# A change to a kernel

A Trainium2 kernel in raw Bass. Each change is traced through the code before it is run; then its result is given, and at the end why.

## The inputs

From the reference program:

~~~python
D_MODEL = 2048
BATCH = 1
SEQ = 1024
DEPTH = 1
FOX_HEADS = 8
FOX_HEAD_DIM = 128
FOX_WIDTH = FOX_HEADS * FOX_HEAD_DIM
SWA_Q_HEADS = 16
SWA_KV_HEADS = 4
SWA_HEAD_DIM = 64
SWA_GROUP = SWA_Q_HEADS // SWA_KV_HEADS
SWA_WIDTH = SWA_Q_HEADS * SWA_HEAD_DIM
SWA_KV_WIDTH = SWA_KV_HEADS * SWA_HEAD_DIM
WINDOW = 128
Q_BLOCK = 128
LN_EPS = 1e-5
NEG_INF = -1e30
DEEPNORM_ALPHA = (2.0 * DEPTH) ** 0.25
DEEPNORM_BETA = (8.0 * DEPTH) ** -0.25
_SPLIT_SIZES = (FOX_WIDTH, FOX_WIDTH, FOX_WIDTH, FOX_HEADS,
                SWA_WIDTH, SWA_KV_WIDTH, SWA_KV_WIDTH,
                FOX_WIDTH, SWA_WIDTH,
                D_MODEL, D_MODEL)
IN_WIDTH = sum(_SPLIT_SIZES)
SPLIT_IDX = tuple(int(v) for v in np.cumsum(_SPLIT_SIZES)[:-1])
kernel_name = "hybrid_fox_swa_gated_deepnorm_adaln"
_drawn_inputs = setup_inputs
def setup_inputs(seed: int = 0) -> dict:
    key = jax.random.key(seed)
    ks = jax.random.split(key, 13)
    f32 = jnp.float32
    nrm = lambda k, shape, s: jax.random.normal(k, shape, f32) * s
    x = nrm(ks[0], (BATCH, SEQ, D_MODEL), 1.0)
    c = nrm(ks[1], (BATCH, D_MODEL), 1.0)
    w_ada = nrm(ks[2], (DEPTH, D_MODEL, 3 * D_MODEL), 0.5 * D_MODEL ** -0.5)
    b_ada = nrm(ks[3], (DEPTH, 3 * D_MODEL), 0.02)
    w_in = nrm(ks[4], (DEPTH, D_MODEL, IN_WIDTH), D_MODEL ** -0.5)
    b_f = jnp.linspace(2.0, 7.0, FOX_HEADS, dtype=f32)[None, :] + nrm(ks[5], (DEPTH, FOX_HEADS), 0.1)
    attn_sinks = nrm(ks[6], (DEPTH, SWA_Q_HEADS), 1.0)
    w_br_fox = nrm(ks[7], (DEPTH, FOX_WIDTH, D_MODEL), DEEPNORM_BETA * FOX_WIDTH ** -0.5)
    w_br_swa = nrm(ks[8], (DEPTH, SWA_WIDTH, D_MODEL), DEEPNORM_BETA * SWA_WIDTH ** -0.5)
    w_out = nrm(ks[9], (DEPTH, D_MODEL, D_MODEL), DEEPNORM_BETA * D_MODEL ** -0.5)
    ln_g = 1.0 + nrm(ks[10], (DEPTH, D_MODEL), 0.02)
    ln_b = nrm(ks[11], (DEPTH, D_MODEL), 0.02)
    return {"x": x, "c": c, "w_ada": w_ada, "b_ada": b_ada, "w_in": w_in, "b_f": b_f,
            "attn_sinks": attn_sinks, "w_br_fox": w_br_fox, "w_br_swa": w_br_swa,
            "w_out": w_out, "ln_g": ln_g, "ln_b": ln_b}
def setup_inputs(seed=0):
    import zlib
    import numpy as np
    out = dict(_drawn_inputs(seed))
    spreads = {}
    factors = {'b_ada': 8.0, 'b_f': 29.96, 'attn_sinks': 24.304, 'ln_g': 8.201, 'ln_b': 8.327}
    for name, (base, spread) in spreads.items():
        noise = np.random.default_rng([zlib.crc32(name.encode()), seed]).standard_normal(out[name].shape)
        drawn = base * np.exp(spread * noise) if base else spread * noise
        out[name] = __import__('jax').numpy.asarray(drawn.astype(out[name].dtype))
    for name, factor in factors.items():
        out[name] = (out[name] * factor).astype(out[name].dtype)
    return out
~~~

## The kernel

This version passes the check below. Parts that the changes do not touch are left out, as marked.

~~~python
from contextlib import ExitStack
import concourse.bass as bass
from concourse import mybir
F32 = mybir.dt.float32
F32R = mybir.dt.float32r
ALU = mybir.AluOpType
ACT = mybir.ActivationFunctionType
AX = mybir.AxisListType
ds = bass.ds
P = 128
D = 2048
SEQ = 1024
HALF = 512
KD = D // P
FOX_HEADS = 8
# ... lines 16 to 27 left out
B_SQ = B_FV + FOX_WIDTH // P
# ... lines 29 to 37 left out
LO_SLOT = (1, 0, 6, 4, 5, 3, 2)
# ... lines 39 to 42 left out
QKV = B_G // 2
FOX_IN = B_SQ // 2
Q_SWA = 2 * QKV
Q_FOX = QKV + GROUPS
BG_COLS = (D // 2, D + D // 2, 2 * D, 2 * D + D // 2)
# ... lines 48 to 54 left out
SWA_AT = (8, 58, 72, 108, 126)
SWA_AFTER = ((0, 1, 4, 5, 6, 9, 9, 10), (10, 11, 15, 15, 16, 19, 20, 21))
OG_ORDER = [*range(8, KD), *range(8)]
OG_GROUPS = [(0, 2), (2, 4), (4, 8), (8, 12), (12, 16)]
TAIL = 2
class Steps:
    def __init__(self, eng, sem, total=0):
        self.eng, self.sem, self.total, self.base, self.n = eng, sem, total, 0, 0
    def enter(self, before=0):
# ... lines 64 to 67 left out
    def __call__(self, ins):
        self.n += 1
        ins.then_inc(self.sem, 1)
        self.eng.wait_ge(self.sem, self.base + self.n)
def build(nc, x, c, w_ada, b_ada, w_in, b_f, attn_sinks, w_br_fox, w_br_swa, w_out, ln_g, ln_b, out):
    x2 = x.rearrange("a (t p) d -> p (a t) d", p=P)
    out2 = out.rearrange("a (t p) d -> p (a t) d", p=P)
    ada_v = w_ada.rearrange("a (p k) n -> p (a k) n", p=P)
# ... lines 76 to 87 left out
    with ctx:
# ... lines 89 to 92 left out
        def sb(name, shape, dt=F32, scope=ctx):
            return scope.enter_context(nc.sbuf_tensor(name, shape, dt))
# ... lines 95 to 104 left out
        def load_chunk(sp, n, slot, source, first=False):
# ... lines 106 to 114 left out
        def split_lo(dve, n, slot):
            dve.wait_ge(chunk_hi, n + 1)
            nc.vector.tensor_tensor(w_lo[:, slot, :], w_raw[:, slot, :], w_hi[:, slot, :].bitcast(F32),
                                    ALU.subtract).then_inc(chunk_lo, 1)
        def load_og(sp, q):
            n0, n1 = OG_GROUPS[q]
# ... lines 121 to 125 left out
        main = ExitStack()
        with main:
# ... lines 128 to 142 left out
            with ExitStack() as x_scope:
                x_t = sb("x_t", [P, 4, D], F32, x_scope)
                ada_ring = sb("ada_ring", [P, 3, 4, 2, 2 * P], F32, x_scope)
            b_hi = sb("b_hi", [P, 7, 4, HALF], F32R, main)
# ... lines 147 to 149 left out
            with ExitStack() as raw_scope:
                b_raw = sb("b_raw", [P, 7, 4, HALF], F32, raw_scope)
            b_lo = sb("b_lo", [P, 7, 4, HALF], F32R, main)
            w_sum = sb("w_sum", [P, 4, HALF], F32, main)
            ctile = sb("ctile", [P, 2, SEQ], F32, main)
            w_hi4 = sb("w_hi4", [P, HALF], F32R, main)
            w_lo4 = sb("w_lo4", [P, HALF], F32R, main)
            ident = sb("ident", [P, P], F32, main)
            ident_r = sb("ident_r", [P, P], F32R, main)
            mask_r = sb("mask_r", [P, P], F32R, main)
            cum_k = sb("cum_k", [P, SEQ], F32R, main)
            head_sel = sb("head_sel", [P, FOX_HEADS], F32, main)
            c_sb = sb("c_sb", [P, KD + 1], F32, main)
# ... lines 163 to 168 stand in the diff
            row_sum = sb("row_sum", [P, 4], F32, main)
            row_inv = sb("row_inv", [P, 4], F32, main)
            sink_exp = sb("sink_exp", [P, 4], F32, main)
            with ExitStack() as s0:
                h_raw = sb("h_raw", [P, 4, 4, HALF], F32, s0)
                with ExitStack() as s00:
                    ada_acc = sb("ada_acc", [P, 2, HALF], F32, s00)
                    ada_row = sb("ada_row", [1, 2, HALF], F32, s00)
                    ada_rows = sb("ada_rows", [2 * KD, P], F32, s00)
                    bn = sb("bn", [P, 4, 4, 6], F32, s00)
# ... lines 179 to 185 stand in the diff
                with ExitStack() as s02:
                    t1_raw = sb("t1_raw", [P, 4, HALF], F32, s02)
            with ExitStack() as s1:
                fg = [sb(f"fg{i}", [FOX_HEADS, SEQ], F32, s1) for i in range(5)]
            with ExitStack() as s2:
# ... lines 191 to 202 left out
                sp_w = sb("sp_w", [P, 4, 2, P], F32, s2)
# ... lines 204 to 206 left out
            with ExitStack() as s3:
                fq_raw = sb("fq_raw", [P, 2, P], F32, s3)
                fv_raw = sb("fv_raw", [P, SEQ], F32, s3)
                fp_w = sb("fp_w", [P, 8, P], F32, s3)
# ... lines 211 to 221 left out
            x_loaded = [sem(f"x_loaded_{slot}") for slot in range(4)]
            x_var = sem("x_var")
            x_std = sem("x_std")
            x_scaled = sem("x_scaled")
            x_normed = sem("x_normed")
            x_turned = sem("x_turned")
# ... lines 228 to 238 left out
            ada_read = sem("ada_read")
# ... lines 240 to 245 left out
            b1_hi = sem("b1_hi")
            b1_lo = sem("b1_lo")
# ... lines 248 to 253 left out
            bg_loaded = [sem("bg_loaded_0"), sem("bg_loaded_1")]
            bg_added = sem("bg_added")
# ... lines 256 to 273 left out
            consts = sem("consts")
# ... lines 275 to 291 left out
            inv_ready = sem("inv_ready")
            norm_ready = sem("norm_ready")
# ... lines 294 to 330 left out
            def factor(k):
                if k in SUMS:
                    return w_sum[:, SUMS[k], :].rearrange("p (j n) -> p j n", j=4)
                return (in_block(0, 1), in_block(0, 0), in_block(1, 1))[k]
            def column(g, fox):
                return 2 * P * g + (0 if fox else FOX_HEADS)
            def ada_slot(slot):
# ... lines 338 to 343 stand in the diff
                return proj_d[ds(dst + row, 1), :, half * HALF:(half + 1) * HALF].rearrange("a p t -> p (a t)")
            def tile_done(eng, q, n):
                eng.wait_ge(n1_ready if n in (2, 4) else n0_ready, 2 * q + (1 if n in (1, 2) else 2))
            @block.sync
            def _(sp):
                def load_ada(r):
                    p, slot = r // 4, r % 4
                    if p:
                        if slot < 2:
                            sp.wait_ge(ada_summed, 2 * (p - 1) + slot + 1)
                        else:
                            sp.wait_ge(ada_multiplied, 2 * (p - 1) + slot - 1)
                    for s in range(2):
                        sp.dma_start(ada_slot(slot)[:, :, s, :],
                                     ada_v[:, 4 * slot:4 * slot + 4, s * D + 2 * P * p:s * D + 2 * P * (p + 1)]
# ... lines 359 to 383 stand in the diff
                    sp.dma_start(tile_of(2 * g, n), tiles[n]).then_inc(stored[n], 16)
                def store_group(q, g):
                    for n in TILES:
                        store(q, n, g)
                def save(n):
                    sp.dma_start(b_d[ds(n, 1), :, :].rearrange("a p t -> p (a t)"),
                                 b_hi[:, ds(n, 1), :, :].rearrange("p a j t -> p (a j t)").bitcast(F32)
                                 ).then_inc(b_saved, 16)
# ... lines 392 to 435 stand in the diff
                    t0 = n * P
                    for r in (slice(0, SWA_D), slice(SWA_D, P)):
# ... lines 438 to 445 left out
                load_in(Q_SWA, column(QKV, False), 1)
# ... lines 447 to 513 left out
                def head_in(h, last=False):
                    first = isinstance(h, int) and h == 0
# ... lines 516 to 540 left out
            def _(pool):
# ... lines 542 to 563 left out
                nc.gpsimd.memset(cum_k[:].bitcast(F32), 0.0).then_inc(consts, 1)
# ... lines 565 to 575 left out
                def gate_out(part):
                    pool.wait_ge(fl_loaded, 48)
                    pool.wait_ge(gate_row_ready, part + 1)
# ... lines 579 to 594 left out
                pool.dma_start(sinks[:], attn_sinks.broadcast_to([P, SWA_HEADS])).then_inc(small_loaded, 16)
# ... lines 596 to 600 left out
                nc.gpsimd.affine_select(out=dist[:, 0, :], in_=dist[:, 0, :], compare_op=ALU.is_gt, fill=FAR,
                                        base=0, pattern=[[1, P]], channel_multiplier=-1).then_inc(consts, 1)
# ... lines 603 to 607 left out
                with pool.Fori(Q_FOX, LAST) as q:
# ... lines 609 to 612 left out
            def _(act):
                def x_root(t):
                    act.wait_ge(x_var, t + 1)
# ... lines 616 to 622 stand in the diff
                        slot = n % 2 + 2 * (t // 4)
                        act.wait_ge(x_turned, 4 * t + (n + 1))
                        nc.scalar.copy((b_raw if n < 2 else h_raw)[:, slot, :, t % 4 * P:(t % 4 + 1) * P],
                                       (sP if n < 2 else tP)[:, n % 2, :].rearrange("p (j t) -> p j t", j=4)
                                       ).then_inc(xt_copied, 1)
                def weight_high(q, k):
# ... lines 629 to 632 left out
                    if not (isinstance(q, int) and q == 0 and k < 5):
# ... lines 634 to 676 left out
                for p in range(4):
# ... lines 678 to 681 left out
                    act.wait_ge(ada_read, p + 1)
# ... lines 683 to 688 left out
                    for k in range(4):
                        if k >= 2:
                            act.wait_ge(t_sums, 4 * p + (5 - k if k == 2 else 1))
                        nc.scalar.copy(b_hi[:, k, p, :], b_raw[:, LO_SLOT[k], p, :]).then_inc(b1_hi, 1)
# ... lines 693 to 698 left out
                for k in range(4, 7):
                    nc.scalar.copy(b_hi[:, k], b_raw[:, LO_SLOT[k]]).then_inc(b1_hi, 1)
                def group(q, r):
                    for k in range(7):
                        after(q, r, k)
# ... lines 704 to 710 left out
                for k in range(7):
                    after(16, 1, k)
                    for j in ((2 * k, 2 * k + 1) if k < 2 else (k + 2,) if k < 6 else ()):
                        pair = h_raw[:, j % 2:j % 2 + 3:2, j // 2, :]
                        nc.scalar.activation(pair, pair, ACT.Identity, bias=ada_s[:, 8 + j, 0:1],
                                             scale=ada_s[:, 8 + j, 1:2]).then_inc(mod2_ready, 1)
                fresh = {0: h_raw[:, 1], 1: h_raw[:, 0], 2: h_raw[:, 1], 3: t1_raw[:], 4: h_raw[:, 0], 5: h_raw[:, 3],
                         6: h_raw[:, 2]}
                def renew(k):
# ... lines 720 to 724 left out
                    nc.scalar.copy(b_hi[:, k], fresh[k]).then_inc(b2_hi, 1)
# ... lines 726 to 733 left out
                nc.scalar.copy(fg[1][:], sP[32:32 + FOX_HEADS, :, :].rearrange("p a t -> p (a t)")).then_inc(fl_low, 1)
# ... lines 735 to 740 left out
                act.wait_ge(consts, 1)
                nc.scalar.activation(cum_k[0:FOX_HEADS, :], fg[4][:], ACT.Copy, scale=-1.0).then_inc(cum_hi, 1)
# ... lines 743 to 750 left out
                def again(k):
                    act.wait_ge(b3_loaded[k % 2], 16 * (k // 2 + 1))
                    nc.scalar.copy(b_hi[:, k], b_lo[:, LO_SLOT[k]].bitcast(F32)).then_inc(b2_hi, 1)
                def unit(g, m, par, last=False):
                    u = 8 * g + 2 * m + par
                    q = 3 * m + (Q_SWA + 12 * g)
                    def passed(lo, hi):
                        for n in range(lo, hi):
                            after(q + n // 7, n // 7, n % 7)
                            if last and n >= 16:
                                again(n - 16)
# ... lines 762 to 764 left out
                    def exponentials(e):
                        act.wait_ge(max_ready, 2 * u + (e + 1))
                        for i in range(4):
# ... lines 768 to 778 stand in the diff
                            nc.scalar.copy(spT_hi[:, k, :], tP[:, k, :]).then_inc(s_pt_hi, 1)
                    def half_out(e):
                        act.wait_ge(s_pv, 2 * u + (e + 1))
                        if e == 0:
                            act.wait_ge(s_stored, 16 * u + 1)
                        nc.scalar.copy(so_st[:, e, :], oP[SWA_D:P, :]).then_inc(s_half, 1)
# ... lines 785 to 799 stand in the diff
                    if not last:
                        high_parts(1 - par, 4 * g + m + (par + 1), u + 1)
                    passed(at[6], at[7])
# ... lines 803 to 806 left out
                act.wait_ge(consts, 2)
# ... lines 808 to 821 left out
                def head(h, last=False):
                    q = 3 * h + Q_FOX
                    first = isinstance(h, int) and h == 0
                    def q_high(i):
                        act.wait_ge(f_q_loaded[i % 2], 64 * h + 16 * (i // 2 + 1))
                        act.wait_ge(f_qk, 8 * h + i + 1)
                        nc.scalar.activation(fq_hi[:], fq_raw[:, i % 2, :], ACT.Copy,
                                             scale=float(P) ** -0.5).then_inc(f_q_hi, 1)
                    def exponentials(i):
                        act.wait_ge(max_ready, 32 + 8 * h + (i + 1))
# ... lines 832 to 841 stand in the diff
                            act.wait_ge(f_turned, 12 * h + TURNS[i] + k + 2)
                            nc.scalar.copy(fpT[:, 4 * k:4 * k + n, i % 2, 0, :],
# ... lines 844 to 854 left out
                    for k in range(2):
                        ins = nc.scalar.copy(fv_hi[:, 4 * k:4 * k + 4, :],
                                             tP[:, k, :].rearrange("p (j t) -> p j t", j=4))
                    ins.then_inc(f_vt_hi, 1)
                    act.wait_ge(f_k_loaded, 16 * h + 16)
                    nc.scalar.copy(fk_hi[:], fk_raw).then_inc(f_k_hi, 1)
                    for n in range(2):
                        if first:
# ... lines 863 to 866 left out
                        after(q, 0, n)
                    for i in range(8):
# ... lines 869 to 875 stand in the diff
                            half_out(i - 1)
                        turned_high(i)
# ... lines 878 to 884 left out
                with act.Fori(1, FOX_HEADS - 1) as h:
                    head(h)
                head(FOX_HEADS - 1, last=True)
            @block.vector
            def _(dve):
                own = Steps(dve, dve_step)
                nc.vector.memset(c_sb[:, KD:KD + 1], 1.0).then_inc(c_one, 1)
                def x_stat(t):
                    dve.wait_ge(x_loaded[t % 4], 16 * (t // 4 + 1))
# ... lines 894 to 900 stand in the diff
                                            ).then_inc(x_var, 1)
                def x_scale(t):
                    dve.wait_ge(x_std, t + 1)
                    var, std, inv, scale, bias = [sm[:, t % 4, n:n + 1] for n in range(5)]
                    own(nc.vector.reciprocal(inv, std))
                    own(nc.vector.tensor_tensor(scale, inv, inv, ALU.mult))
                    own(nc.vector.tensor_tensor(scale, scale, var, ALU.mult))
                    own(nc.vector.tensor_scalar(scale, scale, -0.5, 1.5, ALU.mult, ALU.add))
                    own(nc.vector.tensor_tensor(scale, scale, inv, ALU.mult))
                    nc.vector.scalar_tensor_tensor(out=bias, in0=mv[:, t % 4, 0:1], scalar=-1.0, in1=scale,
                                                   op0=ALU.mult, op1=ALU.mult).then_inc(x_scaled, 1)
                def ada_sum(p):
                    a = ada_acc[:, p % 2, :]
                    if p >= 2:
                        dve.wait_ge(ada_done, p - 1)
                    for slot in range(2):
                        dve.wait_ge(ada_loaded[slot], 32 * (p + 1))
                        for k in range(4):
                            w = ada_slot(slot)[:, k].rearrange("p s n -> p (s n)")
                            col = c_sb[:, 4 * slot + k:4 * slot + k + 1]
                            if slot == 0 and k == 0:
                                ins = nc.vector.tensor_scalar(a, w, col, None, ALU.mult)
                            else:
                                ins = nc.vector.scalar_tensor_tensor(out=a, in0=w, scalar=col, in1=a,
                                                                     op0=ALU.mult, op1=ALU.add)
                            if k < 3:
                                own(ins)
                        ins.then_inc(ada_summed, 1)
                        if slot == 0:
                            dve.wait_ge(ada_summed, 2 * p + 1)
                def ada_take(p):
                    dve.wait_ge(ada_turned, p + 1)
                    c0 = 2 * KD + 4 * (p % 2)
                    nc.vector.tensor_tensor(ada_s[:, 2 * p:2 * p + 2, :],
                                            pD[:, c0:c0 + 4].rearrange("p (s j) -> p j s", s=2),
                                            ada_b[:, :, 2 * p:2 * p + 2].rearrange("p s j -> p j s"),
                                            ALU.add).then_inc(ada_read, 1)
                def b_sums(p):
                    dve.wait_ge(mod_ready, 2 * p + 2)
                    for n, (dst, a, b) in enumerate(((4, 2, 0), (5, 3, 4), (6, 1, 5), (2, 3, 2))):
                        if n in (1, 2):
                            dve.wait_ge(t_sums, 4 * p + n)
                        nc.vector.tensor_tensor(b_raw[:, dst, p, :], b_raw[:, a, p, :], b_raw[:, b, p, :],
                                                ALU.subtract).then_inc(t_sums, 1)
                    dve.wait_ge(t_sums, 4 * p + 4)
                def b_low(p):
                    for k in range(4):
                        dve.wait_ge(b1_hi, 4 * p + k + 1)
                        nc.vector.tensor_tensor(b_lo[:, LO_SLOT[k], p, :], b_raw[:, LO_SLOT[k], p, :],
                                                b_hi[:, k, p, :].bitcast(F32), ALU.subtract).then_inc(b1_lo, 1)
                def weight_sums(q, which):
                    dve.wait_ge(in_loaded, 16 * q + 16)
                    for n in which:
                        if n in (1, 2):
                            dve.wait_ge(in_sums, 4 * q + n)
                        a, b, op = ((in_block(1, 0), in_block(1, 1), ALU.add),
                                    (factor(3), in_block(0, 0), ALU.subtract),
                                    (in_block(0, 1), factor(4), ALU.subtract),
                                    (in_block(0, 0), in_block(1, 0), ALU.subtract))[n]
                        dst = w_sum[:, n, :].rearrange("p (j n) -> p j n", j=4)
                        nc.vector.tensor_tensor(dst, a, b, op).then_inc(in_sums, 1)
                def weight_low(q, k):
                    dve.wait_ge(in_hi, 7 * q + ORDER[k])
                    nc.vector.tensor_tensor(ring(k, True), factor(k), ring(k, False).bitcast(F32), ALU.subtract
                                            ).then_inc(in_lo, 1)
# ... lines 966 to 989 left out
                def bg_step(q, e, part):
                    dve.wait_ge(bg_loaded[e], 16 * q + 16)
                    dve.wait_ge(bg_added, 2 * q + (e + part + 1))
                    nc.vector.scalar_tensor_tensor(out=bg_acc[:], in0=bg_raw[:, e, :],
                                                   scalar=c_sb[:, ds(2 * q + (e - 16 * part), 1)], in1=bg_acc[:],
                                                   op0=ALU.mult, op1=ALU.add).then_inc(bg_added, 1)
                def bg_take(part):
                    dve.wait_ge(bg_summed, part + 1)
                    if part < 2:
                        nc.vector.tensor_tensor(ada_s[:, 8:KD, part:part + 1].rearrange("p j s -> p (j s)"),
                                                oP[:, 0:8], ada_b[:, part, 8:KD], ALU.add).then_inc(bg_taken, 1)
# ... lines 1001 to 1003 left out
                def bg_zero():
                    nc.vector.memset(bg_acc[:], 0.0).then_inc(bg_added, 1)
                def group(q, r, part=None, pair=None):
                    for k in range(7):
                        after(q, r, k)
                        if part is not None and k in (0, 3):
                            bg_step(q if pair is None else pair, k // 3, part)
# ... lines 1011 to 1018 left out
                dve.wait_ge(ada_b_ready, 1)
                for t in range(8):
# ... lines 1021 to 1054 stand in the diff
                for q in range(6, 9):
                    if q == 8:
                        bg_take(0)
                        bg_zero()
                    group(q, q % 3, q // 8)
                with dve.Fori(3, 5) as n:
                    for r in range(3):
                        group(3 * n + r, r, 1)
                group(15, 0, 1)
                bg_take(1)
                group(16, 1)
# ... lines 1066 to 1082 left out
                dve.wait_ge(bg_added, 34)
# ... lines 1084 to 1121 left out
                nc.vector.tensor_tensor_scan(acc, t, a, 0.0, ALU.mult, ALU.add).then_inc(cum_done, 1)
# ... lines 1123 to 1126 left out
                nc.vector.scalar_tensor_tensor(out=cum_k[32:32 + FOX_HEADS, :], in0=acc, scalar=-1.0,
                                               in1=cum_k[0:FOX_HEADS, :].bitcast(F32), op0=ALU.mult,
                                               op1=ALU.subtract).then_inc(cum_ready, 1)
# ... lines 1130 to 1141 left out
                dve.wait_ge(consts, 2)
# ... lines 1143 to 1152 left out
                def low_parts(slot, u):
# ... lines 1154 to 1158 left out
                    nc.vector.tensor_tensor(sk_lo[:, slot], sk_raw[:], sk_hi[:, slot].bitcast(F32),
                                            ALU.subtract).then_inc(s_prep, 1)
                def unit(g, m, par, last=False):
                    u = 8 * g + 2 * m + par
                    q = 3 * m + (Q_SWA + 12 * g)
                    def passed(lo, hi):
                        for n in range(lo, hi):
                            after(q + n // 7, n // 7, n % 7)
                            if last and n >= 16:
                                again(n - 16)
                    dve.wait_ge(s_vt_hi, u + 1)
                    nc.vector.tensor_tensor(sv[:, par, :, 1, :], tP[:, 0, 0:P].rearrange("p (e d) -> p e d", e=2),
                                            sv[:, par, :, 0, :].bitcast(F32), ALU.subtract).then_inc(s_v, 1)
                    def biased(e):
# ... lines 1173 to 1175 left out
                        for k in range(2):
                            now = k == par
                            if par == 0 and not now:
                                ins = nc.vector.scalar_tensor_tensor(
                                    out=sp_w[:, :, k, :], in0=sc[:, :, k, :], scalar=no_prev[:, ds(m, 1)],
                                    in1=s_bias[:, e, :, 0, :], op0=ALU.add, op1=ALU.add)
                            else:
                                ins = nc.vector.tensor_tensor(sp_w[:, :, k, :], sc[:, :, k, :],
                                                              s_bias[:, e, :, 1 if now else 0, :], ALU.add)
                        ins.then_inc(s_biased, 1)
                        dve.wait_ge(s_biased, s + 2)
                        own(nc.vector.tensor_reduce(neg_max[:], sp_w[:].rearrange("p i k t -> p i (k t)"),
# ... lines 1188 to 1191 left out
                                                ALU.add).then_inc(max_ready, 1)
                    def normalise(e):
                        s = 2 * u + e
# ... lines 1195 to 1200 stand in the diff
                            nc.vector.tensor_tensor(spT_lo[:, k, :], tP[:, k, :], spT_hi[:, k, :].bitcast(F32),
                                                    ALU.subtract).then_inc(s_pt, 1)
                    def half_out(e):
# ... lines 1204 to 1206 left out
                    at = SWA_AFTER[par]
                    biased(0)
                    passed(at[0], at[1] + 1)
                    normalise(0)
                    passed(at[1] + 1, at[2])
# ... lines 1212 to 1245 left out
                def head(h, last=False):
                    q = 3 * h + Q_FOX
                    first = isinstance(h, int) and h == 0
# ... lines 1249 to 1256 left out
                    def turned_low(i):
                        for k in range(i // 4 + 1):
                            n = min(4, i + 1 - 4 * k)
                            dve.wait_ge(f_pt_hi, 12 * h + TURNS[i] + k + 1)
                            nc.vector.tensor_tensor(
                                fpT[:, 4 * k:4 * k + n, i % 2, 1, :],
                                tP[:, k, 0:n * P].rearrange("p (j t) -> p j t", j=n),
                                fpT[:, 4 * k:4 * k + n, i % 2, 0, :].bitcast(F32), ALU.subtract).then_inc(f_pt, 1)
# ... lines 1265 to 1269 left out
                    for k in range(2):
                        ins = nc.vector.tensor_tensor(
                            fv_lo[:, 4 * k:4 * k + 4, :].rearrange("p j t -> p (j t)"), tP[:, k, :],
                            fv_hi[:, 4 * k:4 * k + 4, :].bitcast(F32).rearrange("p j t -> p (j t)"), ALU.subtract)
                    ins.then_inc(f_v, 1)
                    dve.wait_ge(f_k_hi, h + 1)
                    nc.vector.tensor_tensor(fk_lo[:], fk_raw, fk_hi[:].bitcast(F32), ALU.subtract).then_inc(f_k, 1)
                    for n in range(2):
                        if first:
                            again(5 + n)
                        after(q, 0, n)
                    for i in range(8):
                        dve.wait_ge(f_qk, 8 * h + (i + 2))
                        nc.vector.tensor_reduce(neg_max[:, 0:1],
                                                sP[:, :, :].rearrange("p a t -> p (a t)")[:, 0:(i + 1) * P],
                                                AX.X, ALU.max, negate=True).then_inc(max_ready, 1)
                        if i < 7:
# ... lines 1287 to 1292 stand in the diff
                            half_out(i - 1)
                        turned_low(i)
                    after(q + 2, 2, 5, not last)
# ... lines 1296 to 1300 left out
                with dve.Fori(1, FOX_HEADS - 1) as h:
                    head(h)
                head(FOX_HEADS - 1, last=True)
                dve_steps.append(own.total)
            @block.tensor
            def _(pe):
# ... lines 1307 to 1313 left out
                def turn_x(t):
                    pe.wait_ge(x_normed, t + 1)
                    for n in range(4):
                        if t:
                            pe.wait_ge(xt_copied, 4 * t - 3 + n)
# ... lines 1319 to 1325 stand in the diff
                def ada_multiply(p, slot):
                    if p >= 2:
                        pe.wait_ge(ada_row_ready, p - 1)
                    pe.wait_ge(ada_loaded[slot], 32 * (p + 1))
                    for k in range(4):
                        last = nc.tensor.matmul(row_bank(p), c_sb[:, 4 * slot + k:4 * slot + k + 1],
                                                ada_slot(slot)[:, k].rearrange("p s n -> p (s n)"),
                                                start=(slot == 2 and k == 0), stop=False)
                    last.then_inc(ada_multiplied, 1)
                def ada_turn(p):
# ... lines 1336 to 1341 left out
                    else:
                        pe.wait_ge(ada_read, p)
# ... lines 1344 to 1348 left out
                def forget(panel):
                    if panel == 0:
                        pe.wait_ge(fl_split, 1)
                        pe.wait_ge(b1_lo, 19)
# ... lines 1353 to 1364 left out
                def product(q, r, k, lo=0, hi=12):
                    for n in range(lo, hi):
                        j, part = n // 3, n % 3
                        if n == 0:
# ... lines 1369 to 1383 left out
                            if isinstance(q, int) and q == 0 and k >= 4:
                                pe.wait_ge(b1_lo, 13 + k)
                        if isinstance(q, int) and q == 0 and k < 4 and part == 0:
                            pe.wait_ge(b1_lo, 4 * j + k + 1)
                        w, b = ((ring(k, False), b_hi[:, k]), (ring(k, False), b_lo[:, LO_SLOT[k]]),
                                (ring(k, True), b_hi[:, k]))[part]
# ... lines 1390 to 1392 left out
                        last.then_inc(product_done, 1)
                def dense(q, lo, hi, r=0):
                    for k in range(lo // 12, (hi + 11) // 12):
# ... lines 1396 to 1409 stand in the diff
                    dense(q, 0, 84, q)
                forget(0)
                dense(2, 0, 84, 2)
                def bg_sum(part):
                    pe.wait_ge(bg_added, 17 * part + 17)
                    if part < 2:
                        if part:
# ... lines 1417 to 1420 left out
                    else:
                        if part == 3:
# ... lines 1423 to 1450 left out
                with pe.Fori(0, 2) as g:
                    with pe.Fori(0, 4) as m:
                        for par in range(2):
# ... lines 1454 to 1465 left out
                            def turn_weights(e):
                                pe.wait_ge(norm_ready, 2 * u + (e + 1))
# ... lines 1468 to 1486 left out
                            at = [126 * par + n for n in SWA_AT]
# ... lines 1488 to 1498 left out
                def head(h):
# ... lines 1500 to 1516 left out
                    def turn_weights(i):
                        pe.wait_ge(norm_ready, 32 + 8 * h + (i + 1))
# ... lines 1519 to 1559 left out
        with ExitStack() as last_part:
# ... lines 1561 to 1614 left out
            def _(sp):
# ... lines 1616 to 1630 left out
                for H in range(2):
# ... lines 1632 to 1638 left out
                    with sp.Fori(0, 4) as cg:
                        for kk in range(8):
                            load_chunk(sp, 8 * cg + (TAIL + 64 * H + 32 + kk), kk % 2,
                                       w_out_v[:, 2 * kk:2 * kk + 2, ds(cg * HALF, HALF)])
                            if kk == 1:
                                sp.wait_ge(*((og_ready, KD) if H == 0 else (out_stored, 64)))
                                cols = ds(cg * HALF, HALF)
                                sp.dma_start(z[:, :, cols], x2[:, 4 * H:4 * H + 4, cols]).then_inc(z_x_loaded, 16)
# ... lines 1647 to 1662 left out
            def _(pool):
# ... lines 1664 to 1673 left out
                for k in range(KD):
                    pool.wait_ge(og_ready, k + KD)
                    for w, src, base in ((0, o_d, 0), (1, proj_d, B_G)):
                        pool.dma_start(aux[:, w, :], src[k + base, :, HALF:SEQ]).then_inc(og1_loaded, 16)
                for cs in range(4):
# ... lines 1679 to 1681 left out
                    pool.dma_start(lng[:], ln_g[0:1, cols].broadcast_to([P, HALF])).then_inc(ln_loaded, 16)
                    pool.dma_start(lnb[:], ln_b[0:1, cols].broadcast_to([P, HALF])).then_inc(ln_loaded, 16)
# ... lines 1684 to 1700 left out
            def _(act):
# ... lines 1702 to 1741 left out
                for H in range(2):
# ... lines 1743 to 1750 left out
                    def z0_norm(cs, tb):
                        act.wait_ge(ln_ready, 1)
                        nc.scalar.activation(z[:, tb, ds(cs * HALF, HALF)], z[:, tb, ds(cs * HALF, HALF)], ACT.Identity,
                                             bias=z_sm[:, 4, tb:tb + 1], scale=z_sm[:, 3, tb:tb + 1]
# ... lines 1755 to 1786 left out
                for tb in range(4):
                    cols = slice(DVE_COLS, D)
                    nc.scalar.activation(z[:, tb, cols], z[:, tb, cols], ACT.Identity, bias=z_sm[:, 4, tb:tb + 1],
                                         scale=z_sm[:, 3, tb:tb + 1]).then_inc(z_normed, 1)
            @block.vector
            def _(dve):
                own = Steps(dve, dve_step, dve_steps[0])
                def og_low(n):
                    k = OG_ORDER[n]
                    dve.wait_ge(og_hi_ready, n + 1)
                    nc.vector.tensor_tensor(og_lo[:, k, :], go_in[:, n, 1, :], og_hi[:, k, :].bitcast(F32),
                                            ALU.subtract).then_inc(og_ready, 1)
# ... lines 1799 to 1998 left out
~~~

## The check

Each version is built for the chip and then run in the instruction-level simulator with its race detector on. The run must end, and the outputs must be finite and agree with the reference within bounds. A version can fail by a data race, a semaphore race, a deadlock, NaN or inf, wrong values, a read of memory that it has not written, or a refusal by the build. The simulator fills memory that was never written with NaN and refuses most reads of bytes that still belong to an earlier tile.

## Change 1, to the kernel above

~~~diff
--- before.py
+++ after.py
@@ -163,6 +163,7 @@
             bf_c = sb("bf_c", [FOX_HEADS, 1], F32, main)
             ada_b = sb("ada_b", [P, 2, KD], F32, main)
             ada_s = sb("ada_s", [P, KD, 2], F32, main)
+            flw = sb("flw", [P, KD, FOX_HEADS], F32, main)
             flw_r = sb("flw_r", [P, 4, 2, 4 * FOX_HEADS], F32R, main)
             flw_cols = flw_r[:].rearrange("p c a n -> p (c a n)")
             neg_max = sb("neg_max", [P, 4], F32, main)
@@ -179,7 +180,6 @@
                     mv = sb("mv", [P, 4, 2], F32, s00)
                     sm = sb("sm", [P, 4, 5], F32, s00)
                     mask_f = sb("mask_f", [P, P], F32, s00)
-                    flw = sb("flw", [P, KD, FOX_HEADS], F32, s00)
                 with ExitStack() as s01:
                     bg_raw = sb("bg_raw", [P, 2, SEQ], F32, s01)
                     bg_acc = sb("bg_acc", [P, SEQ], F32, s01)
@@ -338,6 +338,12 @@
                 if slot < 3:
                     return ada_ring[:, slot]
                 return ctile[:].rearrange("p n t -> p (n t)").rearrange("p (k s n) -> p k s n", k=4, s=2)
+            def x_tile(t):
+                if t < 4:
+                    return x_t[:, t, :]
+                if t < 7:
+                    return b_raw[:, t, :, :].rearrange("p j t -> p (j t)")
+                return w_sum[:].rearrange("p j n -> p (j n)")
             tiles = {n: ctile[:, row, half * HALF:(half + 1) * HALF] for n, (row, half) in TILE_AT.items()}
             def tile_of(dst, n):
                 row, half = TILE_AT[n]
@@ -359,25 +365,24 @@
                                      ).then_inc(ada_loaded[slot], 16)
                 def load_x(t):
                     if t >= 4:
-                        sp.wait_ge(x_turned, 4 * (t - 3))
-                    sp.dma_start(x_t[:, t % 4, :], x2[:, t, :]).then_inc(x_loaded[t % 4], 16)
+                        sp.wait_ge(x_var, t - 3)
+                    sp.dma_start(x_tile(t), x2[:, t, :]).then_inc(x_loaded[t % 4], 16)
                 def load_in(q, col, panel):
                     if not (isinstance(q, int) and q == 0):
                         sp.wait_ge(in_lo, 7 * q - 2)
                     sp.dma_start(in_raw, w_in_v[:, 8 * panel:8 * panel + 8, ds(col, 2 * P)]
                                  .rearrange("p (j e) n -> p j e n", e=2)).then_inc(in_loaded, 16)
-                def load_bg(q, part, first=False):
-                    for e in range(2):
-                        if first:
-                            if e == 0:
-                                sp.wait_ge(ada_read, 4)
-                                sp.wait_ge(x_normed, 8)
-                                sp.wait_ge(consts, 1)
-                        else:
-                            sp.wait_ge(bg_added, 2 * q + (e + part))
-                        sp.dma_start(bg_raw[:, e, :], ada_v[:, ds(2 * q + (e - 16 * part), 1),
-                                                            BG_COLS[part]:BG_COLS[part] + SEQ]
-                                     .rearrange("p a n -> p (a n)")).then_inc(bg_loaded[e], 16)
+                def load_bg(q, e, part, first=False, opens=False):
+                    if first:
+                        if e == 0:
+                            sp.wait_ge(ada_read, 4)
+                            sp.wait_ge(x_normed, 8)
+                            sp.wait_ge(consts, 1)
+                    else:
+                        sp.wait_ge(bg_added, 2 * q + (e + part - (1 if opens else 0)))
+                    sp.dma_start(bg_raw[:, e, :], ada_v[:, ds(2 * q + (e - 16 * part), 1),
+                                                        BG_COLS[part]:BG_COLS[part] + SEQ]
+                                 .rearrange("p a n -> p (a n)")).then_inc(bg_loaded[e], 16)
                 def store(q, n, g):
                     if n != 2:
                         tile_done(sp, q, n)
@@ -392,44 +397,60 @@
                 load_x(0)
                 sp.dma_start(c_sb[:, 0:KD], c.rearrange("a (p k) -> p (a k)", p=P)).then_inc(c_loaded, 16)
                 sp.dma_start(ada_rows[:], b_ada[0, 0:2 * D].rearrange("(r p) -> r p", p=P)).then_inc(c_loaded, 16)
-                for t in range(1, 4):
+                for t in range(1, 8):
                     load_x(t)
                 for r in range(4):
                     load_ada(r)
-                for t in range(4, 8):
-                    load_x(t)
                 load_in(0, 0, 0)
+                for r in range(4, 16):
+                    load_ada(r)
                 sp.dma_start(flw[:], w_in_v[:, :, COL_FLOG:COL_FLOG + FOX_HEADS]).then_inc(fl_loaded, 16)
                 sp.dma_start(bf_c[:], b_f.rearrange("a h -> h a"), allow_slow_non_contiguous=True).then_inc(fl_loaded, 16)
                 sp.dma_start(gate_d, b_ada[:, 2 * D:3 * D]).then_inc(fl_loaded, 16)
-                for r in range(4, 16):
-                    load_ada(r)
-                def group_in(q, fox, part):
-                    load_bg(q, part, first=isinstance(q, int))
+                def group_in(q, fox, part, opens=False):
                     load_in(q + 1, column(q + 1, fox), 0)
-                    store_group(q, q)
+                    load_bg(q + 1, 0, part, opens=opens)
+                    store(q, 1, q)
+                    load_bg(q + 1, 1, part, opens=opens)
+                    for n in (3, 4, 2):
+                        store(q, n, q)
+                for e in range(2):
+                    load_bg(0, e, 0, first=True)
                 group_in(0, True, 0)
                 sp.wait_ge(b1_lo, 19)
-                with sp.Fori(1, 8) as q:
+                with sp.Fori(1, 7) as q:
                     group_in(q, True, 0)
                     save(q - 1)
+                group_in(7, True, 1, opens=True)
+                save(6)
                 with sp.Fori(8, FOX_IN - 1) as q:
                     group_in(q, True, 1)
-                with sp.Fori(FOX_IN - 1, 16) as q:
+                with sp.Fori(FOX_IN - 1, 15) as q:
                     group_in(q, False, 1)
-                load_in(17, column(17, False), 0)
-                store_group(16, 16)
+                for q in (15, 16):
+                    load_in(q + 1, column(q + 1, False), 0)
+                    store_group(q, q)
                 load_in(QKV, column(FOX_IN, False), 1)
                 store_group(17, 17)
                 load_in(QKV + 1, column(FOX_IN + 1, False), 1)
                 sp.wait_ge(b2_lo, 7)
-                with sp.Fori(16, 20) as n:
-                    load_bg(n, 2)
-                    load_in(n + (QKV - 14), column(n - 2, False), 1)
-                for n0, n1, part in ((20, 24, 2), (24, 32, 3)):
-                    with sp.Fori(n0, n1) as n:
-                        load_bg(n, part)
-                        load_in(n + (QKV - 14), column(n - 20, True), 1)
+                def late_in(n, col, part, opens=False):
+                    if part is not None:
+                        load_bg(n, 0, part, opens=opens)
+                    load_in(n + (QKV - 15), col, 1)
+                    if part is not None:
+                        load_bg(n, 1, part, opens=opens)
+                for e in range(2):
+                    load_bg(16, e, 2, opens=True)
+                late_in(17, column(14, False), 2)
+                with sp.Fori(18, 21) as n:
+                    late_in(n, column(n - 3, False), 2)
+                with sp.Fori(21, 24) as n:
+                    late_in(n, column(n - 21, True), 2)
+                late_in(24, column(3, True), 3, opens=True)
+                with sp.Fori(25, 32) as n:
+                    late_in(n, column(n - 21, True), 3)
+                late_in(32, column(11, True), None)
                 def attend_in(u, g, n):
                     par = n % 2
                     sp.wait_ge(s_prep, 2 * u + 1)
@@ -616,7 +637,7 @@
                     nc.scalar.activation(sm[:, t % 4, 1:2], sm[:, t % 4, 0:1], ACT.Sqrt).then_inc(x_std, 1)
                 def x_norm(t):
                     act.wait_ge(x_scaled, t + 1)
-                    nc.scalar.activation(x_t[:, t % 4, :], x_t[:, t % 4, :], ACT.Identity, bias=sm[:, t % 4, 4:5],
+                    nc.scalar.activation(x_tile(t), x_tile(t), ACT.Identity, bias=sm[:, t % 4, 4:5],
                                          scale=sm[:, t % 4, 3:4]).then_inc(x_normed, 1)
                 def x_copy(t):
                     for n in range(4):
@@ -768,11 +789,6 @@
                             nc.scalar.activation(sp_w[:, i], sp_w[:, i], ACT.Exp, bias=neg_max[:, i:i + 1],
                                                  accum_out=row_sum[:, i:i + 1])
                         nc.scalar.activation(sink_exp[:], sink_exp[:], ACT.Exp).then_inc(s_exp, 1)
-                    def normalise(e):
-                        act.wait_ge(inv_ready, 2 * u + (e + 1))
-                        for i in range(4):
-                            ins = nc.scalar.activation(sp_w[:, i], sp_w[:, i], ACT.Copy, scale=row_inv[:, i:i + 1])
-                        ins.then_inc(norm_ready, 1)
                     def turned_high(e):
                         for k in range(2):
                             act.wait_ge(s_turned, 4 * u + (2 * e + k + 1))
@@ -785,15 +801,12 @@
                     at = SWA_AFTER[par]
                     passed(at[0], at[1])
                     exponentials(0)
-                    passed(at[1], at[1] + 1)
-                    normalise(0)
-                    passed(at[1] + 1, at[2])
+                    passed(at[1], at[2])
                     turned_high(0)
                     passed(at[2], at[3])
                     exponentials(1)
                     passed(at[3], at[4])
                     half_out(0)
-                    normalise(1)
                     passed(at[4], at[5])
                     turned_high(1)
                     passed(at[5], at[6])
@@ -832,10 +845,6 @@
                         nc.scalar.activation(fp_w[:, 0:i + 1, :].rearrange("p j t -> p (j t)"),
                                              sP[:, :, :].rearrange("p a t -> p (a t)")[:, 0:(i + 1) * P], ACT.Exp,
                                              bias=neg_max[:, 0:1], accum_out=row_sum[:, 0:1]).then_inc(f_exp, 1)
-                    def normalise(i):
-                        w = fp_w[:, 0:i + 1, :].rearrange("p j t -> p (j t)")
-                        act.wait_ge(inv_ready, 32 + 8 * h + (i + 1))
-                        nc.scalar.activation(w, w, ACT.Copy, scale=row_inv[:, 0:1]).then_inc(norm_ready, 1)
                     def turned_high(i):
                         for k in range(i // 4 + 1):
                             n = min(4, i + 1 - 4 * k)
@@ -869,7 +878,6 @@
                         if i < 7:
                             q_high(i + 1)
                         exponentials(i)
-                        normalise(i)
                         for n in FOX_AFTER[i]:
                             after(q + n // 7, n // 7, n % 7, not (last and n >= 14))
                         if i % 2 == 0 and i:
@@ -894,7 +902,7 @@
                     if t >= 4:
                         dve.wait_ge(x_normed, t - 3)
                     for n in range(4):
-                        last = nc.vector.bn_stats(bn[:, t % 4, n, :], x_t[:, t % 4, n * HALF:(n + 1) * HALF])
+                        last = nc.vector.bn_stats(bn[:, t % 4, n, :], x_tile(t)[:, n * HALF:(n + 1) * HALF])
                     own(last)
                     own(nc.vector.bn_aggr(mv[:, t % 4, :], bn[:, t % 4].rearrange("p a b -> p (a b)")))
                     nc.vector.tensor_scalar(sm[:, t % 4, 0:1], mv[:, t % 4, 1:2], LN_EPS, None, ALU.add
@@ -1021,34 +1029,40 @@
                     if t < 6:
                         x_stat(t + 2)
                     x_scale(t)
-                    if t in (5, 7):
-                        ada_sum((t - 5) // 2)
+                ada_sum(0)
+                ada_take(0)
+                weight_sums(0, range(4))
+                ada_sum(1)
+                b_sums(0)
+                b_low(0)
+                for k in (0, 3, 4, 1, 2):
+                    weight_low(0, k)
+                ada_take(1)
+                ada_sum(2)
+                b_sums(1)
+                b_low(1)
+                ada_take(2)
+                ada_sum(3)
+                b_sums(2)
+                b_low(2)
+                ada_take(3)
+                b_sums(3)
+                b_low(3)
+                for k in range(4, 7):
+                    dve.wait_ge(b1_hi, 12 + k + 1)
+                    nc.vector.tensor_tensor(b_lo[:, LO_SLOT[k]], b_raw[:, LO_SLOT[k]], b_hi[:, k].bitcast(F32),
+                                            ALU.subtract).then_inc(b1_lo, 1)
+                dve.wait_ge(consts, 1)
+                bg_zero()
+                group(0, 0, 0)
                 dve.wait_ge(fl_loaded, 48)
                 flw4 = flw[:].rearrange("p (c k) n -> p c (k n)", c=4)
                 own(nc.vector.tensor_copy(flw_r[:, :, 0, :], flw4))
                 nc.vector.tensor_tensor(flw_r[:, :, 1, :], flw4, flw_r[:, :, 0, :].bitcast(F32), ALU.subtract
                                         ).then_inc(fl_split, 1)
-                ada_take(0)
-                weight_sums(0, range(4))
-                for p in range(4):
-                    b_sums(p)
-                    b_low(p)
-                    if p == 0:
-                        for k in (0, 3, 4, 1, 2):
-                            weight_low(0, k)
-                    if p < 2:
-                        ada_sum(p + 2)
-                    if p < 3:
-                        ada_take(p + 1)
-                for k in range(4, 7):
-                    dve.wait_ge(b1_hi, 12 + k + 1)
-                    nc.vector.tensor_tensor(b_lo[:, LO_SLOT[k]], b_raw[:, LO_SLOT[k]], b_hi[:, k].bitcast(F32),
-                                            ALU.subtract).then_inc(b1_lo, 1)
                 own.leave(own.n)
-                dve.wait_ge(consts, 1)
-                bg_zero()
-                for q in range(3):
-                    group(q, q, 0)
+                group(1, 1, 0)
+                group(2, 2, 0)
                 with dve.Fori(1, 2) as n:
                     for r in range(3):
                         group(3 * n + r, r, 0)
@@ -1195,6 +1209,10 @@
                         dve.wait_ge(s_exp, s + 1)
                         own(nc.vector.tensor_tensor(row_inv[:], row_sum[:], sink_exp[:], ALU.add))
                         nc.vector.reciprocal(row_inv[:], row_inv[:]).then_inc(inv_ready, 1)
+                        dve.wait_ge(inv_ready, s + 1)
+                        w = sp_w[:].rearrange("p i k t -> p i (k t)")
+                        nc.vector.tensor_tensor(w, w, row_inv[:].unsqueeze(2).broadcast_to([P, 4, 2 * P]), ALU.mult
+                                                ).then_inc(norm_ready, 1)
                     def turned_low(e):
                         for k in range(2):
                             dve.wait_ge(s_pt_hi, 4 * u + (2 * e + k + 1))
@@ -1287,6 +1305,9 @@
                             q_low(i + 1)
                         dve.wait_ge(f_exp, 8 * h + (i + 2))
                         nc.vector.reciprocal(row_inv[:, 0:1], row_sum[:, 0:1]).then_inc(inv_ready, 1)
+                        dve.wait_ge(inv_ready, 32 + 8 * h + (i + 1))
+                        w = fp_w[:, 0:i + 1, :].rearrange("p j t -> p (j t)")
+                        nc.vector.tensor_scalar(w, w, row_inv[:, 0:1], None, ALU.mult).then_inc(norm_ready, 1)
                         for n in FOX_AFTER[i]:
                             after(q + n // 7, n // 7, n % 7, not (last and n >= 14))
                         if i % 2 == 0 and i:
@@ -1319,7 +1340,7 @@
                         for j in range(4):
                             k = 8 * (n // 2) + 2 * j + n % 2
                             last = turn((sP if n < 2 else tP)[:, n % 2, j * P:(j + 1) * P],
-                                        x_t[:, t % 4, k * P:(k + 1) * P])
+                                        x_tile(t)[:, k * P:(k + 1) * P])
                         last.then_inc(x_turned, 1)
                 def row_bank(p):
                     return (pC if p % 2 else pA)[0:1, :]
@@ -1396,14 +1417,10 @@
                         product(q + k // 7, (r + k // 7) % 3, k % 7, max(lo - 12 * k, 0), min(hi - 12 * k, 12))
                 for t in range(8):
                     turn_x(t)
-                    if t in (4, 6):
-                        for slot in (2, 3):
-                            ada_multiply(t // 2 - 2, slot)
                 pe.wait_ge(xt_copied, 32)
                 for p in range(4):
-                    if p >= 2:
-                        ada_multiply(p, 2)
-                        ada_multiply(p, 3)
+                    ada_multiply(p, 2)
+                    ada_multiply(p, 3)
                     ada_turn(p)
                 pe.wait_ge(ada_read, 4)
                 for q in range(2):
~~~

### Trace

1. Hunks in order.
 - `flw` moves from scope `s00` to `main`: 16*8*4 = 512 B per partition.
 - `x_tile(t)` is new: t<4 gives `x_t`, 4..6 gives `b_raw[:, t]`, 7 gives `w_sum`.
 - `load_x` waits `x_var` instead of `x_turned`. `load_bg` takes one `e` and an `opens` offset.
 - The SP order changes: all x loads first, `flw`/`bf_c`/`gate_d` after the ada loads, bg loads one pair ahead.
 - ACT `x_norm` uses `x_tile`; both ACT `normalise` functions and their `inv_ready` waits go.
 - DVE `x_stat` uses `x_tile`. Ada sums, takes, b sums and the `flw` split are reordered.
 - DVE now does both normalisations and increments `norm_ready`.
 - PE turns from `x_tile`; `ada_multiply` for p=0,1 leaves the x loop.

2. Shapes and tenants of `x_tile`. `b_raw[:, t]` is 4*512 = 2048 F32 and `w_sum` is 4*512 = 2048 F32, both the width of D. Does `x_copy` hit the tiles? For n<2 it writes `b_raw` at `slot = n % 2 + 2 * (t // 4)`, which is 0,1 for t<4 and 2,3 after. Tiles 4, 5, 6 are untouched. `b_lo` shares the bytes of `b_raw`, but its first writer is `b_low(0)`.

3. When are slots 4, 5, 6 and `w_sum` overwritten? `b_sums(0)` writes 4, 5, 6, 2, and `weight_sums(0, range(4))` writes `w_sum`. Both follow `ada_take(0)`, which waits `ada_turned` 1. PE reaches that turn only after `pe.wait_ge(xt_copied, 32)`, so all 32 groups of x turns have been copied out. PE reads and ACT's in-place norm are therefore finished.

4. Semaphores of the x loads. For t=4 SP waits `x_var` 1; DVE increments it after waiting `x_loaded[0]` >= 16, so the second 16 cannot mix with the first. t=7 waits `x_var` 4, from `x_stat(3)` at loop trip t=1, needing only tile 3. `x_stat(4)` still waits `x_normed` 1 for `sm`, `mv` and `bn` slot 0. `b_hi` slots 0..3 overlay `x_t`; ACT writes them after `ada_read` >= 1, again behind `xt_copied` 32.

5. Could the ada rearrangement deadlock?
 - p=0: DVE `ada_sum(0)` needs loads 0,1; PE multiplies slots 2,3; turn 0; take 0.
 - `ada_sum(1)` needs loads 4,5, gated by `ada_summed` 1,2. Both are met.
 - Loads 6,7 wait `ada_multiplied` 1,2, and loads 8,9 wait `ada_summed` 3,4 from `ada_sum(1)`.
 - `b_sums(0)` needs `mod_ready` 2, after `ada_read` 1. ACT k=2 needs `t_sums` 3, coming from this same call.
 - `ada_take(1)` needs turn 1: loads 6,7 and `ada_read` 1, all available.
 - `ada_sum(2)` waits `ada_done` 1. Loads 12,13 sit behind 10,11, which wait `ada_multiplied` 3,4, given by p=1 on PE. Load 15 waits 6, given by p=2. PE p=2 waits `ada_row_ready` 1.
 Every wait points backward, so the chain advances. Part of `ada_turn` is left out; its visible wait `ada_read, p` fits.

6. The `flw` split. It now runs after `bg_zero()` and `group(0, 0, 0)`. `bg_raw` and `bg_acc` reuse the region of `s00`, where `flw` would have been clobbered; in `main` it is clear of them. `fl_loaded` 48 comes from three loads issued before any bg load. PE needs `fl_split` only in `forget(0)`, after dense 0 and 1, and DVE `group(0)` needs only dense 0. `own.leave(own.n)` stays behind the last `own` call there. No cycle appears.

7. First bg loads keep `ada_read` 4, `x_normed` 8 and `consts` 1, the first of them protecting `ada_acc` and `ada_row`. For later ones the needed count for reusing slot e is (zeros so far) + 2(q-1) + e + 1.
 - q=1, e=0, part 0: needs 2, waits 2.
 - q=7, e=1: needs 15, waits 15.
 - q=8 with `opens`, part 1: needs 16 and 17; waits 16+e+1-1 = 16, 17.
 - q=16, part 2, opens: needs 33, 34; waits 33, 34.
 - q=17: three zeros, needs 36; waits 34+2 = 36.
 - q=24, part 3, opens: needs 50, 51; waits 50, 51.
 The DVE waited for each earlier `bg_loaded[e]` before the step counted here, so those increments are ordered.

8. Coverage and saves. Group 0 loads bg 1, the 1..6 loop loads 2..7, group 7 loads 8, and 8..14 loads 9..15. Groups 15 and 16 load none. `save` runs 0..5 in the loop and then 6. The c column 2q+e-16*part is 0 at (8,1), (16,2) and (24,3).

9. Late input. `load_in(n + (QKV - 15))`: n=17 gives QKV+2, column 14; n=20 gives QKV+5, column 17; n=21 gives QKV+6, fox column 0; n=24 column 3; n=31 column 10; n=32 gives QKV+17, column 11. The old list produces the same pairs. `t1_raw` overlays `bg_raw`; `b2_lo` 7 precedes load 16, so its reads are over.

10. Can bg-ahead block SP while DVE waits on SP? `load_bg(q+1, 1)` waits step (q,1) at k=3 of DVE group q. That step needs pair q, already issued in group q-1, and weights q+1, issued just before. Stores of group q-1 are issued too. The body of `after` and the wait for tile 2 are left out, so a need for a same-group store of tiles 3, 4 or 2 by k=3 cannot be excluded by a printed line.

11. SWA normalisation on DVE. `s_exp` s+1 orders the ACT writes of `sp_w` and `row_sum`; `own` orders the add; `dve.wait_ge(inv_ready, s + 1)` orders the reciprocal before its read. The VectorE page of the Trainium skill says DRAIN does not make such a read-after-write safe, so this wait is needed and present. Operands are [P,4,256] and `row_inv` stretched by step 0, both F32 SBUF from partition 0, legal for a two-input op. `norm_ready` rises once per s, as before.

12. Does losing ACT's `inv_ready` wait expose `row_sum` or `sink_exp`? ACT's next exponentials wait `max_ready`, which DVE gives after its `own` read. `sp_w` reuse is behind PE's turns, themselves behind `norm_ready`, through `s_pt_hi`. The entry of `biased` is left out.

13. Fox. The count `32 + 8 * h + (i + 1)` matches: SWA gives 32 increments, each head 8. ACT `exponentials(i+1)` overwrites `fp_w` after `turned_high(i)` waited for the last turn of i, and PE turned only after `norm_ready`. `row_inv` for i+1 is written after `turned_low(i)`, which waits `f_pt_hi`, hence after the multiply read it. The `tensor_scalar` takes a [P,1] F32 scalar, legal.

14. Space: `main` rises 512 B under `s01`, `s02`, `s1`, `s2` and `s3`. The full total is not printed and cannot be formed.

15. Weighing. The riskiest new access is x tile 7 in `w_sum`, closed by `pe.wait_ge(xt_copied, 32)` before the turn that `ada_take(0)` awaits. The early bg refill is closed by the `opens` count. Residual doubts are the unseen space total and the bodies of `after`. A pass is forecast.

Verdict before the run: it passes the check (chance of passing: 84 in 100).

### Result

The version passed the check. It also gave the right result on a Trainium2 chip.

## Why change 1 passed

A near version failed with a semaphore race:

~~~text
SemaphoreRace: DVE (I-4401) waits for semaphore $112 x_loaded_0 >= 16, which can be met by SP (I-52) (incremented it to 16) and also by SP (I-58) (incremented it to 32): on hardware the wait may pass after either.
~~~

From that version to this one (the hunks that bear on the fault; 5 others are left out):

~~~diff
--- before.py
+++ after.py
@@ -365,4 +365,6 @@
                                      ).then_inc(ada_loaded[slot], 16)
                 def load_x(t):
+                    if t >= 4:
+                        sp.wait_ge(x_var, t - 3)
                     sp.dma_start(x_tile(t), x2[:, t, :]).then_inc(x_loaded[t % 4], 16)
                 def load_in(q, col, panel):
~~~

Tiles t and t+4 share `x_loaded[t % 4]`. The new `x_tile` gives tiles 4 to 7 their own memory, so nothing about space forces their loads to wait, yet the shared semaphore still does. The line that keeps it right is `sp.wait_ge(x_var, t - 3)` in `load_x`. For t=4 it needs `x_var` 1, which follows DVE's wait for `x_loaded[0]` >= 16 in `x_stat(0)`. Tile 4's load can therefore add to the semaphore only after that wait has passed. The same holds for t=7 with `x_var` 4.

The near version lacks those two lines. Its message fits: DVE I-4401 waits for `x_loaded_0 >= 16`, while SP I-52 raises it to 16 and SP I-58 to 32. These are likely the loads of tiles 0 and 4. The rule comes from the message. The DMA page adds that increments of two DMAs in flight can mix, so 16 may be reached before tile 0 has fully landed.

The near version also differs in five hunks that are not printed here; what those would do on their own is not run. In this version the `opens` counts match the added zeroing steps, and the columns match the old pairs.

The trace in hindsight. The forecast was right. Step 4 decided it: "DVE increments it after waiting `x_loaded[0]` >= 16, so the second 16 cannot mix with the first" is the protection whose absence the near run reports. Recounted: t=7 waits `x_var` 4; the reuse counts of step 7 (2, 15, 16 and 17, 33 and 34, 36, 50 and 51) and the column pairs of step 9 hold. Step 15 ranked tile 7 in `w_sum` as riskiest, where the near run points to the shared semaphore.

Step 10 left the body of `after` open, step 12 the entry of `biased`, step 5 part of `ada_turn`, step 14 the space total. The pass settles the build's space and shows no deadlock or reported race; the chip run gave the right result.

To carry over. When prefetched DMA loads get separate buffers but still share a semaphore, check that each later load is issued only after the consumer's wait on the earlier count has passed, or after the increments which that wait counts. A free buffer alone does not order the increments.
